# A change to a kernel

A Trainium2 kernel in Tile. Each change is traced through the code before it is run; then its result is given, and at the end why.

## The inputs

From the reference program:

~~~python
D_MODEL = 1024
BATCH = 1
SEQ = 256
DEPTH = 1
N_HEADS = 8
HEAD_DIM = 64
ATTN_WIDTH = N_HEADS * HEAD_DIM
MOBA_BLOCK = 256
MOBA_TOPK = 3
Q_CHUNK = 64
ROPE_THETA = 500000.0
ROT_DIM = HEAD_DIM // 4
CONV_GROUPS = 8
CONV_WIDTH = 512
CONV_K = 3
D_FF = 2816
FFN_CONV_K = 3
GATE_WIDTH = 2 * D_MODEL
IN_WIDTH = 3 * ATTN_WIDTH + 3 * CONV_WIDTH + GATE_WIDTH
DEEPNORM_ALPHA = (2.0 * DEPTH) ** 0.25
DEEPNORM_BETA = (8.0 * DEPTH) ** -0.25
LN_EPS = 1e-5
kernel_name = "hybrid_moba_shortconv_convffn_deepnorm"
_drawn_inputs = setup_inputs
def setup_inputs(seed: int = 0) -> dict:
    key = jax.random.key(seed)
    ks = jax.random.split(key, 16)
    f32 = jnp.float32
    nrm = lambda k, shape, s: jax.random.normal(k, shape, f32) * s
    return {
        "x": jax.random.normal(ks[0], (BATCH, SEQ, D_MODEL), f32),
        "positions": jnp.broadcast_to(jnp.arange(SEQ, dtype=jnp.int32), (BATCH, SEQ)),
        "w_in": nrm(ks[1], (DEPTH, D_MODEL, IN_WIDTH), D_MODEL ** -0.5),
        "b_gate": nrm(ks[2], (DEPTH, GATE_WIDTH), 0.1),
        "w_attn_out": nrm(ks[3], (DEPTH, ATTN_WIDTH, D_MODEL), ATTN_WIDTH ** -0.5),
        "conv_w_mix": nrm(ks[4], (DEPTH, CONV_K, CONV_WIDTH), CONV_K ** -0.5),
        "w_conv_out": nrm(ks[5], (DEPTH, CONV_WIDTH, D_MODEL), CONV_WIDTH ** -0.5),
        "w_o": nrm(ks[6], (DEPTH, D_MODEL, D_MODEL), DEEPNORM_BETA * D_MODEL ** -0.5),
        "ln1_g": 1.0 + nrm(ks[7], (DEPTH, D_MODEL), 0.02),
        "ln1_b": nrm(ks[8], (DEPTH, D_MODEL), 0.02),
        "w_up": nrm(ks[9], (DEPTH, D_MODEL, 2 * D_FF), D_MODEL ** -0.5),
        "conv_w_ffn": nrm(ks[10], (DEPTH, FFN_CONV_K, 2 * D_FF), FFN_CONV_K ** -0.5),
        "w_down": nrm(ks[11], (DEPTH, D_FF, D_MODEL), DEEPNORM_BETA * D_FF ** -0.5),
        "ln2_g": 1.0 + nrm(ks[12], (DEPTH, D_MODEL), 0.02),
        "ln2_b": nrm(ks[13], (DEPTH, D_MODEL), 0.02),
    }
def setup_inputs(seed=0):
    import zlib
    import numpy as np
    out = dict(_drawn_inputs(seed))
    spreads = {}
    factors = {'b_gate': 5.188, 'ln1_g': 2.749, 'ln1_b': 2.867, 'ln2_g': 2.891, 'ln2_b': 2.747}
    for name, (base, spread) in spreads.items():
        noise = np.random.default_rng([zlib.crc32(name.encode()), seed]).standard_normal(out[name].shape)
        drawn = base * np.exp(spread * noise) if base else spread * noise
        out[name] = __import__('jax').numpy.asarray(drawn.astype(out[name].dtype))
    for name, factor in factors.items():
        out[name] = (out[name] * factor).astype(out[name].dtype)
    return out
~~~

## The kernel

This version passes the check below. Parts that the changes do not touch are left out, as marked.

~~~python
import math
from contextlib import ExitStack
import concourse.bass as bass
import concourse.tile as tile
from concourse import mybir
from concourse._compat import with_exitstack
F32 = mybir.dt.float32
F32R = mybir.dt.float32r
BF16 = mybir.dt.bfloat16
I32 = mybir.dt.int32
U16 = mybir.dt.uint16
AF = mybir.ActivationFunctionType
ALU = mybir.AluOpType
P = 128
S = 256
D = 1024
KT = D // P
H = 8
HD = 64
AW = 512
CW = 512
DFF = 2816
NP = DFF // P
ALPHA = 2.0 ** 0.25
EPS = 1e-5
SCALE = 1.0 / math.sqrt(HD)
NEG = -1e30
INV_FREQ = [1.0, 0.1939227432012558, 0.03760603070259094, 0.007292664609849453,
            0.0014142135623842478, 0.00027424818836152554, 5.318295734468848e-05,
            1.0313385246263351e-05]
TWO_PI = 6.283185307179586
PI_LO = 3.1415925
MAGIC = 12582912.0
def two_pi_parts(n, bits):
    parts, rest = [], TWO_PI
    for _ in range(n):
        e = math.floor(math.log2(rest))
        q = 2.0 ** (e - bits + 1)
        c = math.floor(rest / q) * q
        parts.append(c)
        rest -= c
    parts.append(rest)
    return parts
CHUNK = 2048
PIECES = {0: (0, 512, 1280, 1792), 1: (0, 768, 1792)}
OFF_B, OFF_C, OFF_H, OFF_G = 3 * AW, 3 * AW + CW, 3 * AW + 2 * CW, 3 * AW + 3 * CW
TAIL = 8
LAST = 4
# ... lines 49 to 55 stand in the diff
        c, off = len(chunks), 0
        chunks.append([])
        for k, n, blocks in us:
            chunks[c].append(len(units))
            units.append((c, off, k, n, blocks))
            off += k * n
        assert off <= CHUNK
    def mark(name):
        first[name] = len(units)
    def halves(w, c0):
        for half in range(2):
            chunk(*[(2, 512, [(w, k, k + 1, c0, c0 + 512) for k in (4 * half + 2 * u, 4 * half + 2 * u + 1)])
# ... lines 68 to 73 stand in the diff
              (2, 512, [("w_in", k, k + 1, 0, 1024)]),
              (1, 512, [("w_in", k, k + 1, 1024, 1536)]))
    for off in (OFF_H, OFF_C, OFF_B):
        mark(off)
        halves("w_in", off)
    for cb in GATE_BLOCKS:
        mark(("g", cb))
        halves("w_in", OFF_G + cb * 512)
    for nh in range(2):
        for nm in ("co", "ao"):
            mark((nm, nh))
            chunk(*[(2, 512, [(nm, 2 * u, 2 * u + 2, nh * 512, nh * 512 + 512)]) for u in range(2)])
    mark("wo")
    for k in range(0, 8, 2):
# ... lines 88 to 97 stand in the diff
    for d in range((NP - TAIL) // 2, NP // 2):
        if ("dn", d) not in first:
            mark(("dn", d))
            rows("w_dn", 2 * d)
    return chunks, units, first
def transfers(chunks, units):
    out, at = [], 0
    for c, us in enumerate(chunks):
        end = units[us[-1]][1] + units[us[-1]][2] * units[us[-1]][3]
        cuts = PIECES.get(c, (0, end))
        assert cuts[-1] == end
        out.append([])
        for a, b in zip(cuts, cuts[1:]):
            out[c].append((a, b, at))
            at += P * (b - a)
    return out
@with_exitstack
def layer_kernel(ctx: ExitStack, tc: tile.TileContext, x, wpack, cpack, b_gate, ln1_g, ln1_b, ln2_g, ln2_b, out):
    nc = tc.nc
    cst = ctx.enter_context(tc.tile_pool(name="cst", bufs=1))
    big = ctx.enter_context(tc.tile_pool(name="big", bufs=1))
    wp = ctx.enter_context(tc.tile_pool(name="wp", bufs=1))
    tmp = ctx.enter_context(tc.tile_pool(name="tmp", bufs=1))
    psum = ctx.enter_context(tc.tile_pool(name="psum", bufs=4, space=bass.MemoryType.PSUM))
    single = ExitStack()
    ps_pool = single.enter_context(tc.tile_pool(name="qk", bufs=2, space=bass.MemoryType.PSUM))
    ctx.enter_context(tc.manual_schedule())
    def acc_bank(name):
        return psum.tile([P, 512], F32, tag="acc", name=name)
    def ps_bank(name):
        return ps_pool.tile([P, 512], F32, tag="ps", name=name)
    def scratch(shape, name, bufs=None, tag="scr"):
        return tmp.tile(shape, F32, tag=tag, name=name, bufs=bufs or 6)
    halves = None
    xr = None
    RAW_BUFS, HL_BUFS = 3, 9
    RAW_HOMES = {3: "d8", 4: "e8", 5: "rows", 6: "x"}
    EARLY = RAW_BUFS + len(RAW_HOMES)
    chunks, plan_units, U = plan()
    blocks = transfers(chunks, plan_units)
    units = [dict(chunk=c, off=off, shape=(k, n), h=None, l=None) for c, off, k, n, _ in plan_units]
    raws = []
    XR_CHUNK, LN2_CHUNK = 26, 61
    ln2 = None
    def issue_dma(c):
        nonlocal xr, ln2
        while len(raws) <= c and len(raws) < len(chunks):
            i = len(raws)
            if i in RAW_HOMES:
                t = big.tile([P, CHUNK], F32, tag=RAW_HOMES[i], name=f"raw{i}")
            else:
                t = wp.tile([P, CHUNK], F32, tag="raw", name=f"raw{i}", bufs=RAW_BUFS)
            raws.append(t)
            for a, b, off in blocks[i]:
                nc.sync.dma_start(t[:, a:b], wpack[off:off + P * (b - a)].rearrange("(p n) -> p n", p=P))
            if i == XR_CHUNK:
                xr = big.tile([P, 2, D], F32, tag="x", name="xr")
                nc.sync.dma_start(xr, x[0].rearrange("(t p) d -> p t d", p=P))
            if i == LN2_CHUNK:
                ln2 = big.tile([P, 2, D], F32, tag="e8", name="ln2")
                for j, g in enumerate((ln2_g, ln2_b)):
                    nc.sync.dma_start(ln2[:, j, :], bass.AP(tensor=g.tensor, offset=g.offset, ap=[[0, P], [1, D]]))
    LAST_UNITS = [U[("dn", i // 2)] + i % 2 for i in range(NP - LAST, NP)]
# ... lines 161 to 163 left out
    def alloc(u, part, tag):
        k, n = units[u]["shape"]
        if part == "h" and u in LAST_UNITS:
            j = LAST_UNITS.index(u)
            if j < 2:
                wide["d8" if j == 0 else "xT"] = big.tile([P, 1 if j == 0 else LAST - 1, WIDE], F32R,
                                                          tag="d8" if j == 0 else "xT", name=f"wide{j}")
            wide[j] = wide["d8"][:, 0:1] if j == 0 else wide["xT"][:, j - 1:j]
            units[u][part] = wide[j][:, :, 0:n]
        else:
            units[u][part] = wp.tile([P, k, n], F32R, tag=tag, name=f"{tag}{u}", bufs=HL_BUFS)
    def split_start(u):
        issue_dma(units[u]["chunk"] + RAW_BUFS - 1)
        alloc(u, "h", "wh")
        alloc(u, "l", "wl")
        return units[u]["h"], units[u]["l"]
    def split_h(u):
        issue_dma(units[u]["chunk"] + RAW_BUFS - 1)
        alloc(u, "h", "wh")
        nc.scalar.activation(units[u]["h"], raw_of(u), AF.Copy)
    def row_sum(j):
        if j == 0:
            unread.append(scratch([P, 512], "unread"))
        nc.scalar.activation(unread[0], raw_of(LAST_UNITS[j])[:, 0, 512:D], AF.Copy, scale=-1.0 / D, accum_out=rowsum[:, j:j + 1])
# ... lines 188 to 190 left out
    def split_l(u, eng=None):
        alloc(u, "l", "wl")
        (eng or nc.vector).tensor_tensor(units[u]["l"], raw_of(u), units[u]["h"].bitcast(F32), op=ALU.subtract)
    def raw_of(u):
        un = units[u]
        k, n = un["shape"]
        return raws[un["chunk"]][:, un["off"]:un["off"] + k * n].rearrange("p (k n) -> p k n", k=k)
    def split_part(u, k0, k1, eng=None):
        un = units[u]
        hl_split(un["h"][:, k0:k1], un["l"][:, k0:k1], raw_of(u)[:, k0:k1], eng)
    def split(u, eng=None):
        if u < len(units) and units[u]["h"] is None:
            split_start(u)
            split_part(u, 0, units[u]["shape"][0], eng)
        elif u < len(units) and units[u]["l"] is None:
            split_l(u)
    def low(l, src, h):
        nc.vector.tensor_tensor(l, src, h.bitcast(F32), op=ALU.subtract)
    def hl_split(h, l, src, eng=None):
        nc.scalar.activation(h, src, AF.Copy)
        (eng or nc.vector).tensor_tensor(l, src, h.bitcast(F32), op=ALU.subtract)
    issue_dma(1)
    warm = acc_bank("warm")
# ... lines 214 to 221 left out
    nc.gpsimd.affine_select(out=mask[:, 256:384], in_=mask[:, 256:384], compare_op=ALU.is_ge, fill=NEG, base=0,
                            pattern=[[-1, P]], channel_multiplier=1)
    nc.gpsimd.affine_select(out=mask[:, 0:128], in_=mask[:, 0:128], compare_op=ALU.is_ge, fill=NEG, base=0,
# ... lines 225 to 231 left out
    for i, f in enumerate(INV_FREQ):
# ... lines 233 to 236 left out
    xT = big.tile([P, KT, 2, S], F32R, tag="xT", name="xT")
# ... lines 238 to 246 left out
    def rope_tables(part):
        if part == 2:
# ... lines 249 to 251 left out
        if part == 1:
            n, r = RT["n"], RT["r"]
            for c in parts[1:]:
                nc.vector.scalar_tensor_tensor(r, n, -c, r, op0=ALU.mult, op1=ALU.add)
            nc.vector.tensor_scalar(r[:, 0], r[:, 0], math.pi / 2, None, op0=ALU.add)
# ... lines 257 to 265 left out
        for f, ph in ((0, 0.25), (1, 0.0)):
            nc.vector.tensor_scalar(n[:, f], ang, 1.0 / TWO_PI, ph, op0=ALU.mult, op1=ALU.add)
        nc.vector.tensor_scalar(n, n, MAGIC, MAGIC, op0=ALU.add, op1=ALU.subtract)
        for f in range(2):
            nc.vector.scalar_tensor_tensor(r[:, f], n[:, f], -parts[0], ang, op0=ALU.mult, op1=ALU.add)
    def mm3(o, ah, al, bh, bl, start, stop):
        nc.tensor.matmul(o, ah, bh, start=start, stop=False)
        nc.tensor.matmul(o, ah, bl, start=False, stop=False)
        nc.tensor.matmul(o, al, bh, start=False, stop=stop)
    def unit_rows(u, k0, banks, ah, al, first, last, ts=(0, 1)):
        un = units[u]
        nk = un["shape"][0]
        for t in ts:
            for k in range(nk):
                mm3(banks[t], ah[:, k0 + k, t * P:(t + 1) * P], al[:, k0 + k, t * P:(t + 1) * P],
                    un["h"][:, k, :], un["l"][:, k, :], first and k == 0, last and k == nk - 1)
    LA = 4
    QK = [ps_pool.tile([P, 2, AW], F32, tag="qk", name=f"qk{t}") for t in range(2)]
    qkH = qkHT = None
    qkT = big.tile([P, 2, 2, KT, P], F32R, tag="b16", name="qkT")
    vpt = big.tile([P, 3584], F32R, tag="c16", name="vpt")
# ... lines 287 to 289 left out
    def qk_plain(t, m):
        nonlocal qkH
        if qkH is None:
            qkH = big.tile([P, 2, 2, 2 * AW], U16, tag="rows", name="qkH")
        src = QK[t][:, m].bitcast(U16).rearrange("p (h d w) -> p w h d", d=HD, w=2)
# ... lines 295 to 314 left out
    def qk_words(e, t):
        w = QW[e, t] = scratch([P, 2, S], f"qw{e}{t}", tag="pr", bufs=2)
        src = qkHT[:, t].rearrange("p (w m g) q -> p w m (g q)", w=2, m=2)[:, :, :, e * 256:(e + 1) * 256]
# ... lines 318 to 328 left out
    SB, SM, PR = {}, {}, {}
# ... lines 330 to 351 left out
    def masked(p):
        st = tmp.tile([P, 16], F32, tag="st", name=f"st{p}", bufs=4)
# ... lines 354 to 364 left out
    def exps(p):
        sm, st = SM[p]
# ... lines 367 to 372 left out
    def normalize(p):
        pr, st = PR[p]
# ... lines 375 to 388 left out
    def probs_words(p):
        src = halves[:, 1].rearrange("p (h n) -> p h n", h=2)
# ... lines 391 to 430 left out
    done = {"h": 0, "l": 0}
    SPLIT_LAST = U[("up", 0)] + 1
    def slot(u, products=None):
# ... lines 434 to 438 left out
        ahead = AHEAD[u - C0] if 0 <= u - C0 < len(AHEAD) else (LA + 1, LA)
# ... lines 440 to 454 left out
    def evac_v():
        for t in range(2):
            h, _, b = v_parts(t)
# ... lines 458 to 467 left out
    AHEAD = list(zip(STEPS["lah"], STEPS["lal"]))
    def on(engine, step, f, *a):
        u, part = divmod(step, 2)
# ... lines 471 to 518 left out
    banks = [[QK[t][:, m] for t in range(2)] for m in range(2)] + [[acc_bank(f"v{t}") for t in range(2)]]
    def qkv_passes(k, m, ts, ps):
        wh, wl = qkv_weights(k, m)
# ... lines 522 to 528 left out
    w0, wh0, wl0 = (a[:, 0] for a in (raw_of(1), *split_start(1)))
# ... lines 530 to 572 left out
    CB = {}
    z16 = big.tile([P, 4096], U16, tag="e8", name="z16")
    b16 = big.tile([P, 4096], U16, tag="d8", name="b16")
# ... lines 576 to 582 left out
    def z_halves(t):
        dst, src = planes(z16[:, t * 1024:(t + 1) * 1024]), CB["z", t].bitcast(U16).rearrange("p (n w) -> p w n", w=2)
# ... lines 585 to 624 left out
            yT = big.tile([P, 4, 2, S], F32R, tag="e8", name="yT")
# ... lines 626 to 634 left out
    for pr in range(2):
        on(STEPS["c1E"][pr], STEPS["c1"][pr], conv1, pr)
        on(STEPS["bjE"][pr], STEPS["bj"][pr], b_words, pr)
        for e in range(2):
            on(0, STEPS["c2a"][2 * pr + e], conv2_act, pr, e)
            on(1, STEPS["c2d"][2 * pr + e], conv2_dve, pr, e)
        on(1, STEPS["c3"][pr], conv3, pr)
        on(0, STEPS["c4a"][pr], conv4_act, pr)
        on(1, STEPS["c4d"][pr], conv4_dve, pr)
    GB = {}
    gates = None
    def gate_bias(cb):
        GB["b", cb] = scratch([P, 512], f"gb{cb}", tag="gb", bufs=1)
# ... lines 648 to 650 left out
    def gate_sum(cb, t):
        nonlocal gates
        if gates is None:
            gates = big.tile([P, 2, 2 * D], F32, tag="b16", name="gates")
        nc.vector.tensor_tensor(gate_part(cb, t), GB[cb][t], GB["b", cb], op=ALU.add)
    def gate(cb, t):
        nc.scalar.activation(gate_part(cb, t), gate_part(cb, t), AF.Sigmoid)
    for i, cb in enumerate(GATE_BLOCKS):
        on(0, STEPS["gb"][i], gate_bias, cb)
# ... lines 660 to 662 left out
    for nm, off in (("h", OFF_H), ("c", OFF_C), ("b", OFF_B)):
        CB[nm] = [acc_bank(f"{nm}{t}") for t in range(2)]
        for v in range(4):
            slot(U[off] + v, lambda: unit_rows(U[off] + v, 2 * v, CB[nm], xh, xl, v == 0, v == 3))
    for cb in GATE_BLOCKS:
        GB[cb] = [acc_bank(f"g{cb}{t}") for t in range(2)]
        for v in range(4):
            slot(U[("g", cb)] + v, lambda: unit_rows(U[("g", cb)] + v, 2 * v, GB[cb], xh, xl, v == 0, v == 3))
    mT = big.tile([P, 2, KT, S], F32R, tag="c16", name="mT")
    single.close()
    pairs = ctx.enter_context(tc.tile_pool(name="pairs", bufs=2, space=bass.MemoryType.PSUM))
    def ps_pair(name):
        return pairs.tile([P, 2, 512], F32, tag="pair", name=name)
    M = {}
    mixw = big.tile([P, 2, 2048], U16, tag="rows", name="mixw")
    def mix_conv(t, nh):
        c = M["c", t, nh] = scratch([P, 512], f"mc{t}{nh}")
        nc.vector.tensor_tensor(c, M[t, nh][:, 1], gate_part(2 + nh, t), op=ALU.mult)
    def mix_pieces(t, nh):
        cuts = MIX_CUTS.get((t, nh), (0, 512))
        return list(zip(cuts, cuts[1:]))
    def mix_att(t, nh):
        a, c, y = scratch([P, 512], f"ma{t}{nh}"), M["c", t, nh], M.pop((t, nh))
        for c0, c1 in mix_pieces(t, nh):
            nc.vector.tensor_tensor(a[:, c0:c1], y[:, 0, c0:c1], gate_part(nh, t)[:, c0:c1], op=ALU.mult)
            nc.vector.tensor_tensor(c[:, c0:c1], c[:, c0:c1], a[:, c0:c1], op=ALU.add)
    def mix_halves(t, nh):
        for c0, c1 in mix_pieces(t, nh):
            src = M["c", t, nh][:, c0:c1].bitcast(U16).rearrange("p (n w) -> p w n", w=2)
            half, turned_half = (mixw[:, t, 1024 * a + 2 * c0:1024 * a + 2 * c1] for a in range(2))
            if STEPS["yhE"][2 * nh + t]:
                nc.vector.tensor_copy(planes(half), src)
            else:
                nc.scalar.activation(planes(half), src, AF.Copy)
            nc.sync.dma_start_transpose(turned_half.rearrange("p (m q) -> p m q", q=P), half)
    def mix_words(t, nh):
        for c0, c1 in mix_pieces(t, nh):
            src, dst = planes(mixw[:, t, 1024 + 2 * c0:1024 + 2 * c1]), M["c", t, nh][:, c0:c1].bitcast(U16)
            if STEPS["ywE"][2 * nh + t]:
                nc.vector.tensor_copy(dst.rearrange("p (n w) -> p w n", w=2), src)
            else:
                nc.scalar.activation(dst.rearrange("p (n w) -> p n w", w=2), src.rearrange("p w n -> p n w"), AF.Copy)
    def mix_part(a, t, nh, c0, c1):
        return mT[:, a, 4 * nh + c0 // P:4 * nh + c1 // P, t * P:(t + 1) * P]
    def mix_h(t, nh):
        for c0, c1 in mix_pieces(t, nh):
            nc.scalar.activation(mix_part(0, t, nh, c0, c1), M["c", t, nh][:, c0:c1].rearrange("p (j q) -> p j q", q=P), AF.Copy)
    def mix_l(t, nh):
        c = M.pop(("c", t, nh))
        for c0, c1 in mix_pieces(t, nh):
            low(mix_part(1, t, nh, c0, c1), c[:, c0:c1].rearrange("p (j q) -> p j q", q=P), mix_part(0, t, nh, c0, c1))
    Y0 = U[("co", 0)]
    def mixed(t, nh, nm, bank, b):
        for v in range(2):
            unit_rows(U[(nm, nh)] + v, 2 * v, {t: bank}, b[:, :, 0], b[:, :, 1], v == 0, v == 1, ts=(t,))
    for i, (t, nh) in enumerate(((0, 0), (1, 0), (0, 1), (1, 1))):
# ... lines 719 to 725 left out
    for i, (t, nh) in enumerate(((0, 0), (1, 0), (0, 1), (1, 1))):
        M[t, nh] = ps_pair(f"y{t}{nh}")
        slot(Y0 + 2 * i, lambda: mixed(t, nh, "co", M[t, nh][:, 1], yT))
        slot(Y0 + 2 * i + 1, lambda: mixed(t, nh, "ao", M[t, nh][:, 0], aT))
    ln1 = big.tile([P, 2, D], F32, tag="e8", name="ln1")
    for i, g in enumerate((ln1_g, ln1_b)):
        nc.sync.dma_start(ln1[:, i, :], bass.AP(tensor=g.tensor, offset=g.offset, ap=[[0, P], [1, D]]))
    def norm_stats(r, stats, pieces):
        mv = tmp.tile([P, 4], F32, tag="mv", name="mv", bufs=4)
# ... lines 735 to 737 left out
    def norm_apply(o, r, mv, g, b):
        nc.vector.scalar_tensor_tensor(o, r, mv[:, 0:1], g, op0=ALU.subtract, op1=ALU.mult)
        nc.vector.scalar_tensor_tensor(o, o, mv[:, 3:4], b, op0=ALU.mult, op1=ALU.add)
    x1 = None
    x1T = big.tile([P, KT, 2, S], F32R, tag="xT", name="x1T")
    def with_eps(stats):
        nc.vector.tensor_scalar(stats[:, 0, 2:3], stats[:, 0, 2:3], EPS * D, None, op0=ALU.add)
    def residual(t, nh, bank, res, r, stats, piece, c0, c1):
        nc.vector.scalar_tensor_tensor(r[:, c0:c1], res[:, t, c0:c1], ALPHA, bank[:, c0 - nh * 512:c1 - nh * 512],
                                       op0=ALU.mult, op1=ALU.add)
# ... lines 748 to 753 left out
    def turn_x1(t, c0, c1, before, after):
        nc.scalar.activation(planes(piece(before, c0, c1)), x1[:, t, c0:c1].bitcast(U16).rearrange("p (n w) -> p w n", w=2), AF.Copy)
        nc.sync.dma_start_transpose(piece(after, c0, c1).rearrange("p (m q) -> p m q", q=P), piece(before, c0, c1))
    def high(u):
        alloc(u, "h", "wh")
        nc.scalar.activation(units[u]["h"], raw_of(u), AF.Copy)
    def wo_rows(k, t, banks, nhs=(0, 1)):
        un = units[U["wo"] + k]
        for nh in nhs:
            mm3(banks[nh], mT[:, 0, k, t * P:(t + 1) * P], mT[:, 1, k, t * P:(t + 1) * P],
                un["h"][:, 0, nh * 512:(nh + 1) * 512], un["l"][:, 0, nh * 512:(nh + 1) * 512], k == 0, k == 7)
    r1 = [xr[:, t] for t in range(2)]
    st1 = [tmp.tile([P, 4, 6], F32, tag="stats", name=f"stats{t}", bufs=2) for t in range(2)]
    banks = [acc_bank(f"o0{nh}") for nh in range(2)]
    first = [acc_bank(f"o1{nh}") for nh in range(2)]
    def wo_first(k):
        wo_rows(k, 0, banks, (0, 1) if k < 4 else (0,))
        if k == 3:
            wo_rows(0, 1, first)
    u0 = U[("up", 0)]
    for k in range(8):
        slot(U["wo"] + k, lambda: wo_first(k))
    issue_dma(units[U[("up", 0)] + 4]["chunk"] + RAW_BUFS - 2)
    for nh in range(2):
        if nh:
            for k in range(4, 8):
                wo_rows(k, 0, banks, (1,))
        residual(0, nh, banks[nh], xr, r1[0], st1[0], nh, nh * 512, nh * 512 + 512)
        if nh == 0:
            split_l(u0 + 1)
    x1 = big.tile([P, 2, D], F32, tag="rows", name="x1")
    nc.scalar.activation(neghalf2, neghalf, AF.Silu)
    first_words = big.tile([P, 3, D], F32, tag="b16", name="first_words")
    firstH, firstHT, firstW = (first_words[:, i].bitcast(U16) for i in range(3))
    mv = norm_stats(r1[0], st1[0], 2)
    mix_l(1, 1)
    banks = first
    for k in range(1, 4):
        wo_rows(k, 1, banks)
        if k < 3:
            high(u0 + 3 + k)
    for h0, pieces in ((0, X1_PIECES[:2]), (512, X1_PIECES[2:])):
        hh = slice(h0, h0 + 512)
        nc.vector.scalar_tensor_tensor(x1[:, 0, hh], r1[0][:, hh], mv[:, 0:1], ln1[:, 0, hh], op0=ALU.subtract, op1=ALU.mult)
        for c0, c1 in pieces:
            nc.vector.scalar_tensor_tensor(x1[:, 0, c0:c1], x1[:, 0, c0:c1], mv[:, 3:4], ln1[:, 1, c0:c1],
                                           op0=ALU.mult, op1=ALU.add)
            if h0:
                high(u0 + 2)
            turn_x1(0, c0, c1, firstH, firstHT)
    for nh in range(2):
        for k in range(4, 8):
            wo_rows(k, 1, banks, (nh,))
    def first_parts(i):
        c0, c1 = X1_PIECES[i]
        j = slice(c0 // P, c1 // P)
        return x1T[:, j, 0, 0:P], x1T[:, j, 1, 0:P], first_words[:, 2, c0:c1].rearrange("p (j t) -> p j t", t=P)
    def first_high(i):
        c0, c1 = X1_PIECES[i]
        h, _, w = first_parts(i)
        nc.scalar.activation(piece(firstW, c0, c1).rearrange("p (n w) -> p n w", w=2),
                             planes(piece(firstHT, c0, c1)).rearrange("p w n -> p n w"), AF.Copy)
        nc.scalar.activation(h, w, AF.Copy)
    def first_low(i):
        h, l, w = first_parts(i)
        low(l, w, h)
    FT = {}
    PB = {}
# ... lines 822 to 828 stand in the diff
        for a, j in ((0, i), (1, NP + i)):
            nc.scalar.activation(PB["c", i][a], PB[i][:, a * S:(a + 1) * S], AF.Copy, scale=w_ffn(2, j))
    def ffn1_dve(i):
        pb = PB[i]
        for a, j in ((0, i), (1, NP + i)):
            c = PB["c", i][a]
            nc.vector.scalar_tensor_tensor(c[:, 1:S], pb[:, a * S:a * S + S - 1], w_ffn(1, j), c[:, 1:S],
                                           op0=ALU.mult, op1=ALU.add)
            nc.vector.scalar_tensor_tensor(c[:, 2:S], pb[:, a * S:a * S + S - 2], w_ffn(0, j), c[:, 2:S],
                                           op0=ALU.mult, op1=ALU.add)
    def ffn2_act(i):
        PB["s", i] = scratch([P, S], f"fs{i}")
        nc.scalar.activation(PB["s", i], PB["c", i][0], AF.Silu)
    def ffn2_dve(i):
        PB["f", i] = scratch([P, S], f"ff{i}")
        nc.vector.tensor_tensor(PB["f", i], PB.pop(("s", i)), PB.pop(("c", i))[1], op=ALU.mult)
    def ffn3_act(i):
        nc.scalar.activation(f_tile(i)[:, 0, :], PB["f", i], AF.Copy)
    def ffn3_dve(i):
        ft = f_tile(i)
        nc.vector.tensor_tensor(ft[:, 1, :], PB.pop(("f", i)), ft[:, 0, :].bitcast(F32), op=ALU.subtract)
    UT = {}
    ACT_JOINS = (4, 6, 9, 15, 17, 21)
    def rows_halves(c, t):
        if c not in UT:
            UT[c] = big.tile([P, 4096], U16, tag="d8" if c % 2 else "x", name=f"up16_{c}")
        half = UT[c][:, t * 1024:(t + 1) * 1024]
        nc.scalar.activation(half.rearrange("p (w n) -> p w n", w=2),
                             PB["rows", c][t].bitcast(U16).rearrange("p (n w) -> p w n", w=2), AF.Copy)
        turned = UT[c][:, 2048:4096].rearrange("p (m t q) -> p m t q", t=2, q=P)
        nc.sync.dma_start_transpose(turned[:, :, t], half)
    def rows_words(c, i):
        PB[2 * c + i] = scratch([P, 512], f"pb{2 * c + i}")
        src = UT[c][:, 2048:4096].rearrange("p (w i n) -> p i w n", w=2, i=2)[:, i]
        dst = PB[2 * c + i].bitcast(U16)
        if 2 * c + i in ACT_JOINS:
            nc.scalar.activation(dst.rearrange("p (n w) -> p n w", w=2), src.rearrange("p w n -> p n w"), AF.Copy)
        else:
            nc.vector.tensor_copy(dst.rearrange("p (n w) -> p w n", w=2), src)
    def nothing(*_):
        pass
    def words_act(i):
        if i in ACT_JOINS:
            rows_words(i // 2, i % 2)
    def words_dve(i):
        if i not in ACT_JOINS:
            rows_words(i // 2, i % 2)
# ... lines 876 to 882 stand in the diff
    first_low(0)
    high(u0 + 3)
    split_l(u0 + 5)
    first_high(1)
    residual(1, 1, banks[1], xr, r1[1], st1[1], 1, 512, 1024)
    high(u0 + 6)
    mv = norm_stats(r1[1], st1[1], 2)
    first_low(1)
    first_high(2)
    x1w = big.tile([P, 3, D], F32, tag="c16", name="x1w")
    x1H, x1HT, x1W = (x1w[:, i].bitcast(U16) for i in range(3))
    for c0, c1 in X1_PIECES:
        nc.vector.tensor_scalar(x1[:, 1, c0:c1], r1[1][:, c0:c1], mv[:, 0:1], mv[:, 3:4], op0=ALU.subtract, op1=ALU.mult)
        turn_x1(1, c0, c1, x1H, x1HT)
    first_low(2)
    high(u0 + 7)
    for v in (2, 3):
        split_l(u0 + v)
    issue_dma(units[u0 + 4]["chunk"] + RAW_BUFS - 1)
    def x1_join(i):
        c0, c1 = X1_PIECES[i]
        src, dst = planes(piece(x1HT, c0, c1)), piece(x1W, c0, c1)
        if i in (0, 2):
            nc.vector.tensor_copy(dst.rearrange("p (n w) -> p w n", w=2), src)
        else:
            nc.scalar.activation(dst.rearrange("p (n w) -> p n w", w=2), src.rearrange("p w n -> p n w"), AF.Copy)
    def x1_scale(c0, c1):
        for k in range(c0 // P, c1 // P):
            turned = x1w[:, 2, k * P:(k + 1) * P]
            nc.vector.tensor_scalar(turned, turned, ln1_col(0, k), ln1_col(1, k), op0=ALU.mult, op1=ALU.add)
    def x1_parts(c0, c1):
        j = slice(c0 // P, c1 // P)
        return x1T[:, j, 0, P:2 * P], x1T[:, j, 1, P:2 * P], x1w[:, 2, c0:c1].rearrange("p (j t) -> p j t", t=P)
    def x1_high(c0, c1):
        h, _, w = x1_parts(c0, c1)
        nc.scalar.activation(h, w, AF.Copy)
    def x1_low(c0, c1):
        h, l, w = x1_parts(c0, c1)
        low(l, w, h)
    def block_rows(c, v, t, bank):
        unit_rows(U[("up", c)] + v, 2 * v, {t: bank}, x1T[:, :, 0], x1T[:, :, 1], v == 0, v == 3, ts=(t,))
    first = [[], []]
    for t in range(2):
        for c in range(2):
            first[c].append(acc_bank(f"u{c}{t}"))
            PB["rows", c] = first[c]
    def first_rows(part, c, row, v):
        for k in range(2):
            nc.tensor.matmul(first[c][0], x1T[:, 2 * v + k, row, 0:P], units[u0 + 4 * c + v][part][:, k, :],
                             start=part == "h" and row == k == v == 0, stop=part == "l" and k == 1 and v == 3)
    for v in (0, 1):
        for part, row in (("h", 0), ("l", 0), ("h", 1)):
            for c in range(2):
                first_rows(part, c, row, v)
    for part, c, row, v in (("h", 0, 0, 2), ("h", 0, 0, 3), ("h", 0, 1, 2), ("h", 0, 1, 3), ("h", 1, 0, 2), ("h", 1, 1, 2),
                            ("l", 0, 0, 2), ("l", 0, 0, 3), ("h", 1, 0, 3), ("h", 1, 1, 3)):
        first_rows(part, c, row, v)
# ... lines 940 to 944 left out
    x1_high(256, 512)
    x1_low(0, 256)
    x1_join(2)
    x1_low(256, 512)
    x1_scale(512, 768)
    x1_high(512, 768)
    x1_scale(768, D)
    x1_high(768, D)
    x1_low(512, 768)
    x1_low(768, D)
    issue_dma(units[u0 + 8]["chunk"] + 1)
    rows_halves(0, 0)
    for v in range(4):
        block_rows(0, v, 1, first[0][1])
    for v in (2, 3):
        split_l(u0 + 4 + v)
        first_rows("l", 1, 0, v)
    issue_dma(units[u0 + 8]["chunk"] + 2)
    for v in range(8, 11):
        split(u0 + v)
    rows_halves(0, 1)
    rows_halves(1, 0)
    for v in range(4):
        block_rows(1, v, 1, first[1][1])
    split(u0 + 11)
# ... lines 970 to 977 stand in the diff
            for nh in nhs:
                mm3(dacc[t][nh], ft[:, 0, t * P:(t + 1) * P], ft[:, 1, t * P:(t + 1) * P],
                    un["h"][:, 0, nh * 512:(nh + 1) * 512], un["l"][:, 0, nh * 512:(nh + 1) * 512],
                    i == 0, i == (NP - 1 if t == 0 else NP - LAST - 1 if nh else NP - TAIL - 1))
    def down_on(i, bank, c0, c1):
        un = units[U[("dn", i // 2)] + i % 2]
        ft = f_tile(i)
        for a, w in ((0, "h"), (0, "l"), (1, "h")):
            src = wide[i - NP + LAST] if c1 > D and w == "h" else un[w]
# ... lines 987 to 1000 stand in the diff
    STAGES_FIRST = (1, 3, 5, 8, 10, 13)
    LATER = {18: (0, 1, 2, 3), 19: (-1, 1, 2, 3), 20: (0, 1, 2, 4), 21: (0, 1, 3, 4)}
# ... lines 1003 to 1046 stand in the diff
                pair = ps_pair(f"u{c}")
# ... lines 1048 to 1053 stand in the diff
    late = {NP - 4: (0,), NP - 3: (0,), NP - 2: (0,), NP - 1: ()}
    for k in range(TAIL):
        i = NP - TAIL + k
        if k < TAIL - LAST:
            down(i, (0,))
            down(i, (1,), (1,))
        else:
            down(i, (0,), late[i])
        slot(tail_from + k, steps.pop(tail_from + k, []))
    for i, nh in ((NP - 4, 1), (NP - 3, 1), (NP - 1, 0), (NP - 2, 1), (NP - 1, 1)):
        down(i, (0,), (nh,))
    assert not steps
    sums = tmp.tile([P, 8], F32, tag="sums", name="sums", bufs=1)
    def seed(c, o, bank, cc):
        nc.vector.scalar_tensor_tensor(o, x1[:, 1, cc], ALPHA, bank, op0=ALU.mult, op1=ALU.add,
                                       accum_out=sums[:, c:c + 1] if c else None)
    cols3 = (slice(0, 512), slice(512, 768), slice(768, D))
    seed(0, dacc[1][0], dacc[1][0], cols3[0])
    pairs = [ps_pair(f"e{c}") for c in range(2)]
    tail_banks = (dacc[1][0], *(pair[:, 0, 0:256] for pair in pairs))
    for c in (1, 2):
        seed(c, tail_banks[c], dacc[1][1][:, 256 * c - 256:256 * c], cols3[c])
    r0 = x1[:, 0]
    stats = tmp.tile([P, 4, 6], F32, tag="stats", name="rstats", bufs=2)
    for nh in range(2):
        residual(0, nh, dacc[0][nh], x1, r0, stats, nh, nh * 512, nh * 512 + 512)
    mv = norm_stats(r0, stats, 2)
    row_total = pairs[1][:, 0, 256:258]
    nc.vector.tensor_scalar(row_total[:, 0:1], sums[:, 1:2], sums[:, 2:3], -1.0 / D, op0=ALU.add, op1=ALU.mult)
    nc.vector.memset(row_total[:, 1:2], 0.0)
    for c in range(2):
        cc = slice(c * 512, (c + 1) * 512)
        norm_apply(r0[:, cc], r0[:, cc], mv, ln2[:, 0, cc], ln2[:, 1, cc])
        rows = P // 4
        for a in range(0, P, rows):
            nc.sync.dma_start(out[0, a:a + rows, cc], r0[a:a + rows, cc])
# ... lines 1090 to 1094 left out
    res = wp.tile([P, CHUNK], F32, tag="raw", name="res", bufs=RAW_BUFS)
    stats = tmp.tile([P, 4, 6], F32, tag="stats", name="rstats1", bufs=2)
    mv = tmp.tile([P, 4], F32, tag="mv", name="mv", bufs=4)
    centred = scratch([P, 256], "centred")
    def scaled(c):
        nc.vector.scalar_tensor_tensor(res[:, cols3[c]], tail_banks[c], sums[:, 4:5], ln2[:, 0, cols3[c]],
                                       op0=ALU.add, op1=ALU.mult)
    for half in range(2):
        nc.vector.bn_stats(stats[:, half, :], tail_banks[0][:, half * 256:half * 256 + 256])
# ... lines 1104 to 1106 left out
    for e, seen, total in ((1, 5, 6), (0, 6, 4)):
        nc.vector.tensor_scalar(sums[:, total:total + 1], row_total[:, e:e + 1], sums[:, seen:seen + 1], None, op0=ALU.add)
# ... lines 1109 to 1116 left out
    for cc in (slice(0, 256), slice(256, 640), slice(640, D)):
        nc.vector.scalar_tensor_tensor(res[:, cc], res[:, cc], mv[:, 3:4], ln2[:, 1, cc], op0=ALU.mult, op1=ALU.add)
        nc.sync.dma_start(out[0, P:2 * P, cc], res[:, cc])
_INS = ['x', 'b_gate', 'ln1_g', 'ln1_b', 'ln2_g', 'ln2_b']
def packed(inputs):
    import numpy as np
    f = {k: np.asarray(v) for k, v in inputs.items()}
    mats = dict(xT=f["x"][0].T, w_in=f["w_in"][0], ao=f["w_attn_out"][0], co=f["w_conv_out"][0], w_o=f["w_o"][0],
                w_up=f["w_up"][0], w_dn=f["w_down"][0])
    chunks, units, _ = plan()
    rows = np.zeros((len(chunks), P, CHUNK), np.float32)
    for c, off, k, n, blocks in units:
        for w, k0, k1, c0, c1 in blocks:
            m = (k1 - k0) * (c1 - c0)
            rows[c, :, off:off + m] = mats[w][k0 * P:k1 * P, c0:c1].reshape(k1 - k0, P, c1 - c0).transpose(1, 0, 2).reshape(P, m)
            off += m
    wpack = np.concatenate([rows[c, :, a:b].ravel() for c, cuts in enumerate(transfers(chunks, units)) for a, b, _ in cuts])
# ... lines 1134 to 1137 left out
    return dict(wpack=wpack, cpack=np.ascontiguousarray(cpack))
def kernel(**inputs):
# ... lines 1140 to 1144 left out
    for name, a in {**{n: np.ascontiguousarray(inputs[n]) for n in _INS}, **packed(inputs)}.items():
        arrays[f"in_{name}"] = a
        aps[name] = nc.dram_tensor(f"in_{name}", a.shape, mybir.dt.from_np(a.dtype), kind="ExternalInput").ap()
    o = nc.dram_tensor("out_0", (1, S, D), F32, kind="ExternalOutput").ap()
# ... lines 1149 to 1152 left out
~~~

## The check

Each version is built for the chip and then run in the instruction-level simulator with its race detector on. The run must end, and the outputs must be finite and agree with the reference within bounds. A version can fail by a data race, a semaphore race, a deadlock, NaN or inf, wrong values, a read of memory that it has not written, or a refusal by the build. The simulator fills memory that was never written with NaN and refuses most reads of bytes that still belong to an earlier tile. Tile gives a tile its slot at its first write; tiles of one tag take their slots in the order in which the code first writes them, while other ready work may be reordered; a deadlock over slots is found when the kernel is built. The race detector takes semaphore waits and drains, with what follows from them, as order. Queue order serves between TensorE's matmuls and transposes, except in the row-tile case below; on another engine it does not order a compute instruction's write after an earlier compute instruction's read, whatever the distance. It also counts as data races, when nothing orders them, two engines on one PSUM bank and 32-partition quadrant, reads included; two matmuls from different row tiles of one tiling mode into one bank and quadrant; and two Pool instructions in which different Q7 cores both read or both write the same 16 partitions, the cores being counted from each operand's start partition. A wait on an engine's compute instruction covers its earlier compute instructions. Most reads of SBUF or PSUM bytes last written under another tensor's name are refused, padding included.

## Change 1, to the kernel above

~~~diff
--- before.py
+++ after.py
@@ -49,7 +49,8 @@
 WIDE = D + 128
 GATE_BLOCKS = (0, 2, 1, 3)
 MIX_CUTS = {(0, 1): (0, 256, 512)}
-DOWN = {c: (2 * c - 8, 2 * c - 7) for c in range(4, 11)}
+G = 4
+DOWN = {6: (0, 1, 2, 3), 7: (4, 5, 6, 7), 8: (8, 9), 9: (10, 11), 10: (12, 13)}
 def plan():
     chunks, units, first = [], [], {}
     def chunk(*us):
@@ -68,6 +69,8 @@
                     for u in range(2)])
     def rows(w, k):
         chunk(*[(1, D, [(w, k + u, k + u + 1, 0, D)]) for u in range(2)])
+    def up_blocks(k, c):
+        return [("w_up", k, k + 1, a + (2 * c + i) * P, a + (2 * c + i + 1) * P) for i in range(2) for a in (0, DFF)]
     mark("qkv")
     for k in range(KT):
         chunk((1, S, [("xT", k, k + 1, 0, S)]),
@@ -88,10 +91,13 @@
         rows("w_o", k)
     for c in range(NP // 2):
         mark(("up", c))
-        for half in range(2):
-            chunk(*[(2, 512, [("w_up", k, k + 1, a + (2 * c + i) * P, a + (2 * c + i + 1) * P)
-                              for k in (4 * half + 2 * u, 4 * half + 2 * u + 1)
-                              for i in range(2) for a in (0, DFF)]) for u in range(2)])
+        if c == G:
+            for v in range(4):
+                chunk((1, 512, up_blocks(2 * v, c)), (1, 512, up_blocks(2 * v, c + 1)),
+                      (2, 512, up_blocks(2 * v + 1, c + 1) + up_blocks(2 * v + 1, c)))
+        elif c != G + 1:
+            for half in range(2):
+                chunk(*[(2, 512, up_blocks(k, c) + up_blocks(k + 1, c)) for k in (4 * half, 4 * half + 2)])
         for d in DOWN.get(c, ())[::2]:
             mark(("dn", d // 2))
             rows("w_dn", d)
@@ -822,7 +828,7 @@
     def f_tile(i):
         g = i // 8
         if g not in FT:
-            FT[g] = big.tile([P, 8, 2, S], F32R, tag=("b16", "c16", "b16")[g], name=f"f{g}")
+            FT[g] = big.tile([P, 8, 2, S], F32R, tag=("c16", "b16", "c16")[g], name=f"f{g}")
         return FT[g][:, i % 8]
     def ffn1_act(i):
         PB["c", i] = [scratch([P, S], f"fc{i}_{a}", tag="fc", bufs=4) for a in range(2)]
@@ -876,7 +882,8 @@
     def rows_act(c):
         for t in range(2):
             rows_halves(c, t)
-    FFN = ((words_act, words_dve), (ffn1_act, ffn1_dve), (ffn2_act, ffn2_dve), (ffn3_act, ffn3_dve), (rows_act, nothing))
+    FFN = ((words_act, words_dve), (ffn1_act, ffn1_dve), (ffn2_act, ffn2_dve), (ffn3_act, ffn3_dve), (rows_act, nothing),
+           (nothing, lambda i: g_first(i)), (rows_act, nothing))
     split_l(u0 + 4)
     residual(1, 0, banks[0], xr, r1[1], st1[1], 0, 0, 512)
     first_high(0)
@@ -970,8 +977,95 @@
     rows_halves(1, 1)
     nc.vector.tensor_tensor(x1[:, 1], x1[:, 1], ln1[:, 0], op=ALU.mult)
     nc.vector.tensor_tensor(x1[:, 1], x1[:, 1], ln1[:, 1], op=ALU.add)
-    dacc = [[acc_bank(f"d{t}{nh}") for nh in range(2)] for t in range(2)]
+    GROUP = {}
+    G_ORDER = [(("p1", "p2", "p7", "p5"), ("p3", "p6", "p4"))] * 4
+    START = {0: (0, 1, 2, 3), 1: (1, 2, 3, 4), 2: (2, 3, 4, 5), 3: (3, 4, 5, 6)}
+    AHEAD_G = {}
+    G_STAGES_FIRST = ()
+    AFTER = {}
+    def group_terms():
+        w0, w1 = (w.rearrange("p (v e t) -> p v e t", e=2, t=P) for w in (first_words[:, 2], x1w[:, 2]))
+        raw = [scratch([P, 512], f"gx{i}") for i in range(4)]
+        t1, t2, t3, t4 = (r.rearrange("p (v t) -> p v t", t=P) for r in raw)
+        nc.vector.tensor_tensor(t1, w1[:, :, 0], w1[:, :, 1], op=ALU.subtract)
+        nc.vector.tensor_tensor(t3, w0[:, :, 0], w1[:, :, 0], op=ALU.subtract)
+        nc.vector.tensor_tensor(t2, t1, w0[:, :, 0], op=ALU.subtract)
+        nc.vector.tensor_tensor(t4, t2, w0[:, :, 1], op=ALU.add)
+        GROUP["raw"] = (t1, t2, t3, t4)
+    def group_terms_h():
+        GROUP["x"] = big.tile([P, 4, 4, 2, P], F32R, tag="b16", name="gxT")
+        for i in GX_ORDER:
+            nc.scalar.activation(GROUP["x"][:, i, :, 0], GROUP["raw"][i], AF.Copy)
+    def group_terms_l():
+        for i in GX_ORDER:
+            low(GROUP["x"][:, i, :, 1], GROUP["raw"][i], GROUP["x"][:, i, :, 0])
+    GX_ORDER = (2, 0, 3, 1)
+    def group_x(i, v, a):
+        if i < 4:
+            return GROUP["x"][:, i, v, a]
+        row, odd = ((0, 0), (0, 1), (1, 1))[i - 4]
+        return x1T[:, 2 * v + odd, a, row * P:(row + 1) * P]
+    GW = [dict() for _ in range(4)]
+    def g_raw(v):
+        return raws[units[U[("up", G)] + 3 * v]["chunk"]]
+    def g_alloc(v, name, part, tag, k):
+        t = GW[v][name, part] = wp.tile([P, k, 512], F32R, tag=tag, name=f"{tag}g{name}{v}", bufs=HL_BUFS)
+        return t.rearrange("p k n -> p (k n)")
+    def g_src(v, name):
+        return dict(b=g_raw(v)[:, 0:512], ba=g_raw(v)[:, 1024:2048], ta=GROUP["ta"][:, v % 2], tb=g_raw(v)[:, 0:1024])[name]
+    def g_high(v, name):
+        if "ta" not in GROUP:
+            GROUP["ta"] = big.tile([P, 2, 1024], F32, tag="e8", name="gta")
+        r, ta = g_raw(v), GROUP["ta"][:, v % 2]
+        if name == "ta":
+            nc.vector.tensor_tensor(ta, r[:, 0:1024], r[:, 512:1536], op=ALU.add)
+        if name == "tb":
+            if ("b", "l") not in GW[v]:
+                g_low(v, "b")
+            nc.vector.tensor_tensor(r[:, 512:1024], ta[:, 0:512], r[:, 1024:1536], op=ALU.add)
+            nc.vector.tensor_tensor(r[:, 0:512], r[:, 512:1024], r[:, 1536:2048], op=ALU.add)
+        src = g_src(v, name)
+        nc.scalar.activation(g_alloc(v, name, "h", "wh", 1 if name == "b" else 2), src, AF.Copy)
+    def g_low(v, name):
+        if (name, "l") in GW[v]:
+            return
+        l = g_alloc(v, name, "l", "wl", 1 if name == "b" else 2)
+        h = GW[v][name, "h"].rearrange("p k n -> p (k n)")
+        nc.vector.tensor_tensor(l, g_src(v, name), h.bitcast(F32), op=ALU.subtract)
+        if name == "tb":
+            issue_dma(units[U[("up", G)] + 3 * v]["chunk"] + RAW_BUFS)
+    PRODUCTS = dict(p1=(4, "b", 0), p2=(5, "ba", 1), p3=(3, "ba", 0), p4=(6, "tb", 0), p5=(0, "ta", 0), p6=(1, "tb", 1), p7=(2, "ta", 1))
+    def g_products(v, names):
+        if not GROUP.get("banks"):
+            pair = ps_pair("ga")
+            acc = [acc_bank(f"g{i}") for i in range(4)]
+            GROUP["banks"] = dict(p1=pair[:, 0], p2=pair[:, 1], p7=acc[0], p5=acc[1], p6=acc[2], p4=acc[3])
+        if "p3" in names and "p3" not in GROUP["banks"]:
+            GROUP["banks"]["p3"] = ps_pair("gb")[:, 0]
+        for name in names:
+            i, w, k = PRODUCTS[name]
+            h, l = (GW[v][w, part][:, k] for part in "hl")
+            mm3(GROUP["banks"][name], group_x(i, v, 0), group_x(i, v, 1), h, l, v == 0, v == 3)
+    def g_first(i):
+        b = GROUP["banks"]
+        if i == 0:
+            GROUP["c"] = [scratch([P, 512], f"gc{j}", tag="pr" if j < 2 else "scr", bufs=2 if j < 2 else None) for j in range(4)]
+            nc.scalar.activation(GROUP["c"][1], b["p1"], AF.Copy)
+            nc.vector.tensor_tensor(GROUP["c"][0], b["p2"], GROUP["c"][1], op=ALU.add)
+            PB["rows", G] = [GROUP["c"][0], GROUP["c"][3]]
+            PB["rows", G + 1] = [GROUP["c"][1], GROUP["c"][2]]
+            return
+        c = GROUP["c"]
+        nc.vector.tensor_tensor(c[1], b["p6"], c[1], op=ALU.add)
+        nc.vector.tensor_tensor(c[3], b["p7"], c[1], op=ALU.add)
+        nc.vector.tensor_tensor(c[2], b["p5"], c[3], op=ALU.subtract)
+        nc.vector.tensor_tensor(c[1], b["p5"], c[1], op=ALU.subtract)
+        nc.vector.tensor_tensor(c[3], b["p4"], c[3], op=ALU.add)
+        nc.vector.tensor_tensor(c[1], b["p3"], c[1], op=ALU.add)
+    dacc = []
     def down(i, ts=(0, 1), nhs=(0, 1)):
+        if not dacc:
+            dacc.extend([acc_bank(f"d{t}{nh}") for nh in range(2)] for t in range(2))
         un = units[U[("dn", i // 2)] + i % 2]
         ft = f_tile(i)
         for t in ts:
@@ -987,14 +1081,33 @@
             n = min(c1, src.shape[2]) - c0
             nc.tensor.matmul(bank[:, 0:n], ft[:, a, P:2 * P], src[:, 0, c0:c0 + n], start=False, stop=a == 1 and i == NP - 1,
                              skip_group_check=True)
-    seq = []
+    group_terms()
+    group_terms_h()
+    group_terms_l()
+    seq, highs, lows, base = [], [], [], []
+    def entry(kind, i, tasks):
+        seq.append((kind, i))
+        base.append(len(highs))
+        highs.extend(h for h, _ in tasks)
+        lows.extend(l for _, l in tasks)
+    def unit_task(u):
+        return (lambda: split_h(u)), (lambda: split_l(u))
+    def group_task(v, name):
+        return (lambda: g_high(v, name)), (lambda: g_low(v, name))
     for c in range(2, NP // 2):
-        down_units = [("d", d, U[("dn", d // 2)] + d % 2) for d in DOWN.get(c, ())]
-        seq.extend([("u", (c, v), U[("up", c)] + v) for v in range(4)])
-        seq.extend(down_units)
+        if c == G:
+            for v in range(4):
+                entry("g", (v, 0), [group_task(v, n) for n in ("b", "ba", "ta")])
+                entry("g", (v, 1), [group_task(v, "tb")])
+        elif c != G + 1:
+            for v in range(4):
+                entry("u", (c, v), [unit_task(U[("up", c)] + v)])
+        for d in DOWN.get(c, ()):
+            entry("d", d, [unit_task(U[("dn", d // 2)] + d % 2)])
     tail_from = len(seq)
     for d in range(NP - TAIL, NP):
-        seq.append(("t", d, U[("dn", d // 2)] + d % 2))
+        entry("t", d, [unit_task(U[("dn", d // 2)] + d % 2)])
+    base.append(len(highs))
     END_FROM = tail_from - 6
     AHEAD_END = [(5, 6), (6, 5), (7, 6), (8, 7), (7, 6), (8, 6), (7, 6), (7, 7), (6, 6), (4, 5), (8, 4), (9, 2), (9, 2), (9, 4)]
     SUMS_AT = [5, 8, 5, 8]
@@ -1003,44 +1116,48 @@
     steps = {}
     def step(k, *stages):
         steps.setdefault(k, []).extend(stages)
-    def tile_steps(k, i):
-        for st in (1, 2, 3):
-            step(k + st, (st, i))
-    for k, (kind, i, u) in enumerate(seq):
+    for k, (kind, i) in enumerate(seq):
         if kind == "u" and i[1] == 3:
             step(k, (4, i[0]))
             for e in range(2):
-                at_step = k + 3 + e
-                for st, later in zip((0, 1, 2, 3), LATER.get(2 * i[0] + e, (0, 1, 2, 3))):
-                    step(at_step + later, (st, 2 * i[0] + e))
-    for i in range(4):
-        step(i, (0, i))
-        tile_steps(i, i)
-    done = {"h": u0 + 12 - seq[0][2], "l": u0 + 12 - seq[0][2]}
+                n = 2 * i[0] + e
+                if n not in START:
+                    for st, later in zip((0, 1, 2, 3), LATER.get(n, (0, 1, 2, 3))):
+                        step(k + 3 + e + later, (st, n))
+        if kind == "g" and i == (3, 1):
+            step(k, (5, 1))
+            step(k + 1, (6, G), (6, G + 1))
+    for n, at_steps in START.items():
+        for st, k in enumerate(at_steps):
+            step(k, (st, n))
+    done = {"h": 4, "l": 4}
     def slot(k, stages):
         for st, i in stages:
             FFN[st][0](i)
         end = k - END_FROM
-        ahead = (LA, LA) if k < 20 else (LA + 1, LA + 1) if end < 0 else AHEAD_END[min(end, len(AHEAD_END) - 1)]
-        while done["h"] < min(len(seq), k + ahead[0] + 2):
-            split_h(seq[done["h"]][2])
+        ahead = AHEAD_G.get(k, (LA, LA) if k < 20 else (LA + 1, LA + 1)) if end < 0 else AHEAD_END[min(end, len(AHEAD_END) - 1)]
+        own = base[k + 1] - 1
+        while done["h"] < min(len(highs), own + ahead[0] + 2):
+            highs[done["h"]]()
             done["h"] += 1
         for j in range(LAST):
             if SUMS_AT[j] == end:
                 row_sum(j)
-        if end in STAGES_FIRST:
+        if end in STAGES_FIRST or k in G_STAGES_FIRST:
             for st, i in stages:
                 FFN[st][1](i)
-        while done["l"] < min(len(seq), k + ahead[1] + 1):
-            split_l(seq[done["l"]][2])
+        while done["l"] < min(len(highs), own + ahead[1] + 1):
+            lows[done["l"]]()
             done["l"] += 1
         for j in range(LAST):
             if SUMS_AT[j] + 3 == end:
                 sum_columns(j)
-        if end not in STAGES_FIRST:
+        if end not in STAGES_FIRST and k not in G_STAGES_FIRST:
             for st, i in stages:
                 FFN[st][1](i)
-    for k, (kind, i, u) in enumerate(seq[:tail_from]):
+        for f in AFTER.get(k, ()):
+            f()
+    for k, (kind, i) in enumerate(seq[:tail_from]):
         if kind == "u":
             c, v = i
             if v == 0:
@@ -1048,6 +1165,11 @@
                 PB["rows", c] = [pair[:, t] for t in range(2)]
             for t in range(2):
                 block_rows(c, v, t, pair[:, t])
+        elif kind == "g":
+            v, part = i
+            g_products(v, G_ORDER[v][part])
+            if i == (3, 0):
+                g_first(0)
         else:
             down(i)
         slot(k, steps.pop(k, []))
~~~

### Trace

1. The hunks in order.
- `G = 4`; `DOWN` now starts at c = 6.
- `up_blocks`, and plan(): c = 4 and 5 become 4 chunks of 3 units each.
- `f_tile` tags become c16, b16, c16.
- `FFN` gains stages 5 (`g_first`) and 6 (`rows_act`).
- New group code: scratch `gx`/`gc` (tags scr, pr), `gxT` (b16), `gta` (e8), wh/wl tiles, PSUM pairs `ga`, `gb`, four acc banks; `dacc` becomes lazy.
- `seq` is rebuilt with `highs`, `lows`, `base`; the steps, `slot` and the main loop change.

2. Plan. Each group chunk holds 512+512+1024 = 2048 columns. Two blocks took 4 chunks before and take 4 now. The down chunks before c = 10 number 2+2+1+1+1 = 7, as before, so `LN2_CHUNK = 61` lands at the same place. `U[("up", G)] + 3 * v` is the first unit of chunk v. The raw columns are a = W[2v, c4], b = W[2v, c5], d = W[2v+1, c5], e = W[2v+1, c4].

3. Algebra. Let x00 and x01 be the even and odd k of token tile 0, and x10 and x11 those of tile 1. `first_words[:, 2]` and `x1w[:, 2]` hold the joined, transposed fp32 values, written through `firstW` and `x1W` (views of the same tiles) and `x1_scale`.
- t1 = x10−x11, t3 = x00−x10, t2 = t1−x00, t4 = t2+x01.
- ta0 = a+b, ta1 = b+d, tb1 = a+b+d, tb0 = a+b+d+e.
- Tile "b" is `r[:, 0:512]` = a. Tile "ba" is (d, e).
- p1 = x00·a, p2 = x01·e, p3 = t4·d, p4 = x11·tb0, p5 = t1·ta0, p6 = t2·tb1, p7 = t3·ta1.
- c0 = p1+p2 = x00a+x01e, correct for tile 0, c4.
- p1+p6+p7 = (x10−x11−x00)a − x11(b+d) + x00a = x10a − x11(a+b+d). Adding p4 gives x10a+x11e = c3, correct for tile 1, c4.
- c2 = p5 − (p1+p6+p7) = x10b + x11d, correct for tile 1, c5.
- c1 = p5 − (p1+p6) + p3. Here p1+p6 = t1(a+b+d) − x00(b+d), so p5 minus it is −t1d + x00(b+d). Adding (t1−x00+x01)d leaves x00b+x01d, correct.

The `PB["rows"]` lists match these. Each `g_first` operation has one PSUM input. `g_low(v, "b")` is forced before `r[:, 0:512]` is overwritten.

4. Sequence. c2 is k = 0..3 and c3 is k = 4..7. The g entries are k = 8..15, c6 is k = 16..19, and its downs 0..3 are k = 20..23. c7 is 24..27 with downs 4..7 at 28..31. `base` is 0..7, then 8, 11, 12, 15, ..., and reaches 24 at k = 16. `done = 4` skips units u0+8..11, which the lines above already split.

5. Which stages get scheduled? `START` covers n = 0..3. The "u" branch covers n = 4, 5 (k = 3), n = 6, 7 (k = 7) and n = 12 upward. For `kind == "g" and i == (3, 1)` only `step(k, (5, 1))` and `step(k + 1, (6, G), (6, G + 1))` are added. Stage 6 is `rows_act`, the halves and the transpose only. No line adds stages 0..3 for n = 8, 9, 10, 11, since c = 4 and 5 have no "u" entry, `START` lacks them and `AFTER` is empty. So `rows_words`, `ffn1`..`ffn3` never run for those four tiles, and `FT[1][:, 0:4]` is never written.

6. Does Python stop on this? Nothing pops `PB[8..11]`. `f_tile(8)` only looks up or creates `FT[1]`, and `ffn3_act(12)` creates it at step 19+3+3 = 25. `assert not steps` holds. `down(8)` comes at k = 36, after c8 (32..35), and its `mm3` reads `ft[:, 0, ...]` = `FT[1][:, 0]`. Those are bytes of tag b16, last written as `gxT`. That is a read under another tensor's name, unless the build stops earlier.

7. Tag x/d8 slots. `rows_halves` creates `UT[4]` (tag x) and `UT[5]` (d8) at step 16. The words of n = 6 run at step 10 and of n = 7 at 11, so `UT[3]` is free by then; `UT[2]` is last read at step 7. `UT[4]` has no reader after its transpose and is released before `UT[6]` at step 19. No cycle forms.

8. b16 and c16. `gxT` needs `first_words` released, and `group_terms` holds its last reads, written just before. `FT[0]` on c16 follows `x1w`, also last read there. `FT[1]` follows `gxT`, last read at k = 15. `FT[2]` (n = 16, after step 38) needs `FT[0]`, last read by down 7 at k = 31. All orders run forward.

9. e8. `gta` follows `ln1`, whose last reads precede the group code. `ln2` is issued at chunk 61, well after the group chunks at 38..41. The order holds.

10. PSUM. Pair c2 is written at k = 0 and c3 at k = 4. `ga` at k = 8 needs c2's slot, freed at step 3. `gb` at k = 9 needs c3's, freed at step 7. c6 at k = 16 takes `ga`'s slot after `g_first(0)` at k = 14, and c7 takes `gb`'s. The four `g` acc banks follow `first`, and `dacc` at k = 20 follows `g_first(1)` at step 15. Each product owns its bank, with `start` at v = 0.

11. wh/wl slots, 9 each. At slot 8, own = 10, so highs run below 16: tasks 8..15, eight live tiles. At slot 10, own = 14, highs run below 20. Tasks 8..11 have finished their products by k = 9, leaving 12..19, again eight. At slot 12 it is 16..23. The extra `g_low(v, "b")` adds one wl in order. Nine suffices. Are tiles ready in time? k = 8 needs tasks 8..10: slot 7 has highs below 13 and lows below 12, so yes.

12. Raw slots. `split_h` of the last c3 unit issues up to chunk 37+2 = 39. Chunk 40 needs 37's slot and `g_raw(2)` needs `raws[40]`. `g_low(0, "tb")` (task 11, slot 7) issues up to 38+3 = 41. Task 16 runs at slot 9, so the index exists. Chunk 41 takes 38's slot after its last read, which is that same low.

13. scr tag, 6 slots. `gc2` and `gc3` are first written at step 15 and read at step 16. The n = 6, 7 scratch is finished by step 14. Without tiles 8..11 the pressure is lower than before, so no cycle shows. Lines 822 to 828 add nothing else here.

14. Weighing. The arithmetic is right, and no slot cycle or illegal operand appears in the printed lines. The fault of steps 5 and 6 is certain on every schedule: the FFN stages of tiles 8..11 are never issued, and `down(8)` reads `FT[1][:, 0]`, which still holds `gxT` bytes. The forecast is a refused read of memory that holds another tile's data.

Verdict before the run: it reads memory that it has not written, or goes out of bounds (chance of passing: 2 in 100).

### Result

The version read memory that it had not written, or went out of bounds.

~~~text
RuntimeError: Attempt to read data for sbuf tensor f1_2528 (id: 414) accessed memory that's potentially conflicting with
  - gxT_1836 (line 996, id: 271)
~~~

## Trying a fix

Steps 5 and 6 found this fault. The tensor read, `f1_2528` (id 414), is `FT[1]`, whose entries for tiles 8 to 11 nothing wrote. The bytes are those of `gxT_1836` (line 996, id 271), its predecessor on b16. Stages 0 to 3 must be scheduled for them.

~~~diff
--- before.py
+++ after.py
@@ -1128,4 +1128,7 @@
             step(k, (5, 1))
             step(k + 1, (6, G), (6, G + 1))
+            for e in range(4):
+                for st in range(4):
+                    step(k + 3 + e + st, (st, 2 * G + e))
     for n, at_steps in START.items():
         for st, k in enumerate(at_steps):
~~~

Tiles 8 to 11 join at steps 18 to 21 and are written by step 24, before `down(8)` at 36. `UT[4]` is read by steps 18 and 19, the latter ahead of `rows_act(6)`. Six tiles now run consecutively, needing at most five live scr tiles of six and four fc tiles of four. The remaining risk is a hidden error in the group's values. Chance of passing: 86 in 100.

The patched version passed the check.

The pass confirms that tiles 8 to 11 get their stages, and so the cure, and that values, slots and orders hold on this check; the patched version was not run on a chip. The counts of at most five scr tiles and of four fc tiles agree with the printed stages, but the run shows only that the slots suffice. The patch gives up no part of the change and adds no needless order. No other printed place needs the mend.

## Why change 1 failed

The rule comes from the check: most reads of bytes last written under another tensor's name are refused, and the read in `down(8)` is one of them. Before the change, blocks 4 and 5 had "u" entries, whose branch scheduled stages 0 to 3 for tiles 8 to 11.

The code settles the chip: four of 22 tiles would feed leftovers of another tensor into the down projection, giving wrong output (not run).

The trace in hindsight. Steps 5 and 6 decided it and hold. Step 2 is false in one phrase: the 7 down chunks are those up to and including c = 10, and 6 come before it; chunk 61 still lands at the same place. The counts of eight in step 11 hold as upper bounds: once the products of k = 8 end, tasks 8 and 10 are finished, and only tasks 9 and 11 to 15, six tiles, are still needed at slot 8. Step 13 was unproven rather than false: its scr pressure was asserted without numbers and left out the four `gx` tiles. The refused read shows that the build found no slot deadlock in the failing version, and the pass shows the same for the patched version, with the four tiles' scratch included. The pass also bears out the algebra of step 3.

To carry over. When a change replaces loop entries of one kind by a new kind, list every index for which the old branch scheduled later stages and confirm that each is still scheduled. A lazily created tile hides an unwritten slice until its first read.
